# A change to a kernel

A Trainium2 kernel in raw Bass. Each change is traced through the code before it is run; then its result is given, and at the end why.

## The inputs

From the reference program:

~~~python
D_MODEL = 1024
BATCH = 1
SEQ = 256
DEPTH = 2
N_MEM = 256
D_MIX = D_MODEL
CONV_HEADS = 4
CONV_DIM = D_MIX // 4
CONV_WIDTH = 3
REC_HEADS = 4
REC_DIM = D_MIX // 2
REC_HEAD_DIM = REC_DIM // REC_HEADS
REC_EXPAND = 128
REC_FDIM = REC_HEADS * REC_EXPAND
CHUNK = 64
POOL_DIM = D_MIX - CONV_DIM - REC_DIM
POOL_WINDOWS = (2, 4, 8, 16)
POOL_GROUP = POOL_DIM // len(POOL_WINDOWS)
D_IN = 3 * CONV_DIM + 2 * REC_FDIM + 2 * REC_DIM + POOL_DIM
CA_HEADS = 4
CA_HEAD_DIM = D_MODEL // CA_HEADS
D_FF = 2816
ALPHA = (2.0 * DEPTH) ** 0.25
BETA = (8.0 * DEPTH) ** -0.25
LN_EPS = 1e-5
RMS_EPS = 1e-6
GRID_W = 64
CTX_LEN = 256
N_MIXERS = 2
N_HEADS = 8
N_KV_HEADS = 2
HEAD_DIM = D_MODEL // N_HEADS
KV_REP = N_HEADS // N_KV_HEADS
QKV_DIM = (N_HEADS + 2 * N_KV_HEADS) * HEAD_DIM
Q_BLOCK = 128
WINDOW = 128
ROPE_THETA = 10000.0
NEG_INF = -1e30
N_WINDOW_LAYERS = DEPTH // N_MIXERS
PEER_HEADS = 8
PEER_TOPK = 16
N_KEYS = 128
N_EXPERTS = N_KEYS * N_KEYS
PEER_QDIM = 256
def setup_inputs(seed=0):
    out = dict(first_inputs(seed))
    for name, value in second_inputs(seed + 1).items():
        if name != "x":
            out[name + "_2"] = value
    return out
def setup_inputs(seed=0):
    import zlib
    import numpy as np
    out = dict(_drawn_inputs(seed))
    spreads = {}
    factors = {'rec_norm_g': 8.0,
     'pool_scale': 7.025,
     'norm1_gain_2': 8.0,
     'norm2_gain_2': 4.326,
     'q_norm_gain_2': 8.0,
     'k_norm_gain_2': 8.0,
     'attn_sinks_2': 8.0}
    for name, (base, spread) in spreads.items():
        noise = np.random.default_rng([zlib.crc32(name.encode()), seed]).standard_normal(out[name].shape)
        drawn = base * np.exp(spread * noise) if base else spread * noise
        out[name] = __import__('jax').numpy.asarray(drawn.astype(out[name].dtype))
    for name, factor in factors.items():
        out[name] = (out[name] * factor).astype(out[name].dtype)
    return out
~~~

## The kernel

This version passes the check below. Parts that the changes do not touch are left out, as marked.

~~~python
from contextlib import ExitStack, contextmanager
import numpy as np
import concourse.bass as bass
from concourse import mybir
F32 = mybir.dt.float32
BF16 = mybir.dt.bfloat16
U32 = mybir.dt.uint32
U8 = mybir.dt.uint8
ALU = mybir.AluOpType
ACT = mybir.ActivationFunctionType
AX = mybir.AxisListType.X
P = 128
D = 1024
KT = D // P
T = 256
NB = T // P
L = 2
FT = 2816 // P
# ... lines 19 to 29 left out
N_KEYS = 128
N_EXPERTS = N_KEYS * N_KEYS
PEER_H = 8
TOPK = 16
SLOTS = PEER_H * TOPK
LOWEST = -3.0e38
NEG = -1e30
WR = 4
MIX_CHUNKS = 64
ADA_CHUNKS, QKV_CHUNKS, WO_CHUNKS, PQ_CHUNKS = 48, 12, 8, 16
# ... lines 40 to 42 left out
FIRST_ADA = 12
ROW_TILES = ADA_CHUNKS - FIRST_ADA
SECOND_CHUNKS = QKV_CHUNKS + WO_CHUNKS + PQ_CHUNKS
PQ_AT = QKV_CHUNKS + WO_CHUNKS
LAYER_1 = FIRST_ADA + SECOND_CHUNKS
GR = 8
# ... lines 49 to 54 left out
PAIRS = 7
# ... lines 56 to 64 left out
FEW = 8
QUERY_PARTS = (0, 2), (2, 4), (4, 8), (8, 12), (12, 16)
QUERY_BANKS = 0, 1, 0, 1, 0
SCORE_AT = 0, 512, 0, 1024, 1536
LAST_PART = len(QUERY_PARTS) - 1
AHEAD_CHUNKS = QUERY_PARTS[LAST_PART][0]
# ... lines 71 to 73 left out
WO_SLOTS = tuple(42 + 4 * i // 3 for i in range(WO_CHUNKS))
# ... lines 75 to 80 stand in the diff
CTX_RMS, CTX_MEAN, CTX_STD, CTX_NORM, CTX_MOD = (SLOTS + s for s in (20, 24, 28, 32, 34))
# ... lines 82 to 91 left out
MORE_EARLY = FF_SLOTS - sum(SEARCH_DOTS)
# ... lines 93 to 100 stand in the diff
    at, out = 0, {}
# ... lines 102 to 105 left out
AHEAD = dict(chunk_done=WR, gate_done=2, up_done=2, down_done=2, row_used=GR, h_done=1, z_done=1, hidden_done=1)
class Lane:
    def __init__(self, eng, refills=()):
        self.eng, self.refills, self.loops, self.count = eng, refills, [], {}
    def begin(self, name):
        return 0 if name in self.refills else AHEAD.get(name, 0)
    def now(self, sem, back=0):
        v = self.count.setdefault(sem.name, self.begin(sem.name)) - back
        for reg, per in self.loops:
            if per.get(sem.name):
                v = reg * per[sem.name] + v
        return v
    def skip(self, sem, by):
        self.count[sem.name] = self.count.get(sem.name, self.begin(sem.name)) + by
    def next(self, sem, by=1):
        self.skip(sem, by)
        return self.now(sem)
    def adds(self, sem, by=1):
        self.skip(sem, by)
        return by
# ... lines 126 to 136 left out
def program(nc, a, out):
    with ExitStack() as ctx:
        def sems(names):
            return [ctx.enter_context(nc.semaphore(n)) for n in names.split()]
        (consts_in, window_in, vecs_in, first_in, x_mem_masks_in, ctx_in, subk_in) = sems(
            "consts_in window_in vecs_in first_in x_mem_masks_in ctx_in subk_in")
        (chunk_done, gate_done, up_done, down_done) = sems(
            "chunk_done gate_done up_done down_done")
# ... lines 145 to 149 left out
        (layer_vecs, lb_max, lb_exp, eps_set, zeros_set) = sems(
            "layer_vecs lb_max lb_exp eps_set zeros_set")
# ... lines 152 to 161 left out
        (sq2_done, ms2_done, std2_done, norm2_done, mod2_done) = sems(
            "sq2_done ms2_done std2_done norm2_done mod2_done")
# ... lines 164 to 169 left out
        (idx_now_done, row_used, dots_done, gelu_done, pout_done, po_tm_done, x_final) = sems(
            "idx_now_done row_used dots_done gelu_done pout_done po_tm_done x_final")
        (pair_used, dot_done, slot_gelu, slot_gated, diag_done, tail_done, sums_taken, sums_back) = sems(
# ... lines 173 to 175 left out
        (pool_pause, dve_pause, dve_step, stored) = sems(
            "pool_pause dve_pause dve_step stored")
        weights_in = sems(" ".join(f"weights_{s}" for s in range(WR)))
        rows_in = sems(" ".join(f"rows_{s}" for s in range(GR)))
        pairs_in = sems(" ".join(f"pairs_{s}" for s in range(PAIRS)))
# ... lines 181 to 186 stand in the diff
        FF_LANDED = 16 * L * FT
        def sb(name, cols, dt=F32):
            return ctx.enter_context(nc.sbuf_tensor(name, [P, cols], dt))
        def view(tile, at, *dims):
            n = int(np.prod(dims))
            names = [f"d{i}" for i in range(len(dims))]
            if len(dims) == 1:
                return tile[:, at:at + n]
            return tile[:, at:at + n].rearrange(f"p ({' '.join(names)}) -> p {' '.join(names)}",
                                                **dict(zip(names[1:], dims[1:])))
        x_t = view(sb("x_t", KT * T), 0, KT, T)
        mem_tile = sb("mem_t", KT * T)
        mem_t = view(mem_tile, 0, KT, T)
        window = view(mem_tile, 0, NB, T)
        ctx_t = view(sb("ctx_t", KT * T), 0, KT, T)
        h_tm = view(sb("h_tm", NB * D), 0, NB, D)
# ... lines 203 to 205 left out
        pairs = view(ring, 0, PAIRS, 2, D)
        wring = view(sb("wring", WR * D), 0, WR, D)
        keys_t = view(sb("keys_t", GROUPS * 2 * T), 0, GROUPS, 2 * T)
        vals_tile = sb("vals", 4 * T)
        vals = view(vals_tile, 0, 4, GROUPS * P)
# ... lines 211 to 221 stand in the diff
        gains = view(sb("gains", L * 2 * 8 * 2), 0, L, 2, 8, 2)
# ... lines 223 to 239 left out
        arena = sb("arena", 19044)
# ... lines 241 to 243 left out
        ident, mean_d, rot = const("ident"), const("mean_d"), const("rot")
        cos, sin, restart, iota = const("cos"), const("sin"), const("restart"), const("iota")
        rcount = const("rcount", 2, T)
        ALL, FIRST_BLOCK, LAST_BLOCK = slice(0, T), slice(0, P), slice(P, T)
# ... lines 248 to 275 left out
        sq2 = view(arena, 0, KT, T)
        probs = [view(arena, at, REP, 2 * T) for at in (0, 13312)]
        over_sum = [view(arena, 15360 + 512 * i, REP, P) for i in range(2)]
        pscore = [view(arena, 2048 * b, 2 * PEER_H, N_KEYS) for b in range(NB)]
        h2 = view(arena, 2048, KT, T)
        top_i = arena[:, 10240:10368].bitcast(BF16).rearrange("p (j k) -> p j k", k=TOPK)
        place = [arena[:, 10368 + 64 * c:10432 + 64 * c].bitcast(BF16) for c in range(2)]
        top_sc = [view(arena, 10496 + 128 * b, PEER_H, TOPK) for b in range(NB)]
# ... lines 284 to 297 left out
        o_b = qk_n[:, :, FIRST_BLOCK]
# ... lines 299 to 303 left out
        cand = view(arena, 8192, PEER_H, TOPK * TOPK)
        top_v = view(arena, 12288, 2 * PEER_H, TOPK)
        top_iu = arena[:, 12544:12800].bitcast(U32).rearrange("p (j k) -> p j k", k=TOPK)
        cand2 = view(arena, 12800, PEER_H, TOPK * TOPK)
# ... lines 308 to 324 stand in the diff
        @block.sync
# ... lines 326 to 335 stand in the diff
                    with sp.loop(turns, chunk_done=WR, **per) as i:
                        for s in range(WR):
# ... lines 338 to 344 stand in the diff
                    fw[:, ft % 2, part, :],
                    a["ffn"][bass.ds(tile, 1), part, :, :].rearrange("a p c -> (a p) c")).then_inc(
                    ff_in[part][ft % 2], sp.adds(ff_in[part][ft % 2], 16))
# ... lines 348 to 357 stand in the diff
            chunk_loads(a["second_w"], FIRST_ADA, QKV_CHUNKS)
            mod_row_loads(0)
# ... lines 360 to 366 stand in the diff
            eng.wait_ge(mods_done, 5)
# ... lines 368 to 370 left out
            for l in range(L):
                mix_at, row_at = l * MIX_CHUNKS, CTX_MOD_ROWS + 4 * l
                for w in range(2):
# ... lines 374 to 386 left out
                    if w == 0:
# ... lines 388 to 393 stand in the diff
                                  a["second_w"][at + PQ_AT + 2 * i:at + PQ_AT + 2 * i + 2].rearrange(
                                      "a p c -> p a c")).then_inc(query_in[i], 16)
            mod_row_loads(MOD_ROWS - 2)
            chunk_loads(a["second_w"], FIRST_ADA, 2 * WR)
# ... lines 398 to 405 stand in the diff
                eng.wait_ge(out_done, 16 * MOD_ROWS // 2)
# ... lines 407 to 414 stand in the diff
            eng.wait_ge(pair_used, N_PAIRS)
            query_loads(1, LAYER_1 + ADA_CHUNKS, 0, 4)
# ... lines 417 to 424 stand in the diff
                ks = slice(k, k + KT // 2)
                eng.wait_ge(x_final, sp.next(x_final, KT // 2))
                eng.dma_start(out[:, ks, LAST_BLOCK], x_t[:, ks, LAST_BLOCK]).then_inc(stored, 16)
            eng.wait_ge(stored, 48)
        @block.gpsimd
        def _(eng):
            po = Lane(eng, ("row_used",))
            G = nc.gpsimd
            def pause():
                eng.sem_inc(pool_pause, 1)
# ... lines 435 to 487 left out
        def _(eng):
            pe = Lane(eng)
            mm = nc.tensor.matmul
            def chunk(s):
                eng.wait_ge(weights_in[s], pe.next(weights_in[s], 16))
                return wring[:, s, :]
# ... lines 494 to 521 left out
            def mean_of(src, bank, weights, ready, n_ready):
                for k in range(KT):
                    if k % (KT // n_ready) == 0:
                        eng.wait_ge(ready, pe.next(ready))
                    ins = mm(bank, weights, src[:, k, :], start=k == 0, stop=k == KT - 1)
                return ins
# ... lines 528 to 556 left out
# ... lines 557 to 562 stand in the diff
                eng.wait_ge(mod2_done, pe.next(mod2_done))
            def qk_stats(n, g, rope):
# ... lines 565 to 567 left out
                mm(ps_a[:, D:D + 512], mean_d, view(arena, 9216 + 512 * g, 512), start=True, stop=True).then_inc(
                    qk_ms_done, pe.adds(qk_ms_done))
                eng.wait_ge(qkv_taken, pe.next(qkv_taken))
                if rope:
                    if n:
                        eng.wait_ge(rot_taken, pe.next(rot_taken))
                    mm(ps_a[:, D + 512:2 * D], rot, raw_at[g], start=True, stop=True).then_inc(
# ... lines 575 to 588 left out
            def qkv(rope):
# ... lines 590 to 595 stand in the diff
                    mod_row_free()
# ... lines 597 to 667 left out
            def attention(blocks, windowed, units=NB * GROUPS):
# ... lines 669 to 708 left out
# ... lines 709 to 714 stand in the diff
                    nc.tensor.transpose(ps_d[:, 0:2 * ADA_CHUNKS], mod_tm[0:2 * ADA_CHUNKS, :],
                                        ident[0:2 * ADA_CHUNKS, 0:2 * ADA_CHUNKS]).then_inc(ada_done, pe.adds(ada_done))
# ... lines 717 to 747 left out
            def part_scores(l, i):
                eng.wait_ge(pq_taken, pe.next(pq_taken))
                for j in range(*QUERY_PARTS[i]):
# ... lines 751 to 756 stand in the diff
                    ins = mm(ps_b[:, (g % 2) * 512 + t * P:(g % 2) * 512 + (t + 1) * P], w[:, k * P:(k + 1) * P],
                             h2[:, k, cols], start=k == 0, stop=k == KT - 1)
                ins.then_inc(chunk_done, pe.adds(chunk_done))
# ... lines 760 to 787 left out
            def weighted_sums(l):
# ... lines 789 to 829 left out
                def second_block(n):
# ... lines 831 to 843 left out
                    if n in WO_SLOTS:
                        j = WO_SLOTS.index(n)
# ... lines 846 to 856 stand in the diff
                        i = PQ_SLOTS.index(n)
                        if i == 0:
                            for k in range(KT):
                                eng.wait_ge(mod2_done, pe.next(mod2_done))
                            for k in range(KT):
                                ins = nc.tensor.transpose(ps_a[:, D + k * P:D + (k + 1) * P], h2[:, k, LAST_BLOCK],
                                                          ident)
# ... lines 864 to 870 stand in the diff
# ... lines 871 to 914 left out
            eng.sem_inc(chunk_done, AHEAD["chunk_done"])
            eng.sem_inc(gate_done, AHEAD["gate_done"])
            eng.sem_inc(up_done, AHEAD["up_done"])
            eng.sem_inc(down_done, AHEAD["down_done"])
# ... lines 919 to 921 left out
            eng.wait_ge(consts_in, 16)
# ... lines 923 to 929 left out
# ... lines 930 to 935 stand in the diff
            peer_scores()
            eng.wait_ge(x_mem_masks_in, 48)
            eng.wait_ge(zeros_set, 1)
            def feed_forward(h_ready):
# ... lines 940 to 942 left out
                def gate_up(ft, first=False):
                    bank = ps_b[:, (ft % 2) * 512:(ft % 2 + 1) * 512]
# ... lines 945 to 1019 left out
            def h_take(k):
                eng.wait_ge(h_done, pe.next(h_done))
            def h_have(k):
# ... lines 1023 to 1029 stand in the diff
                    odd = (g + 1 if g < 12 else g) % 2
                    bank = ps_b[:, odd * 512:(odd + 1) * 512]
# ... lines 1032 to 1087 left out
                def ca_scores(b):
# ... lines 1089 to 1092 left out
                                     start=c == 0, stop=c == 1)
# ... lines 1094 to 1099 stand in the diff
                        for h in range(CA_H):
# ... lines 1101 to 1114 left out
                acc_groups(ca_o)
# ... lines 1116 to 1126 stand in the diff
                first_scores(l)
# ... lines 1128 to 1131 left out
        def _(eng):
# ... lines 1133 to 1142 left out
            def deviation(cols=ALL):
                eng.wait_ge(ms2_done, ac.next(ms2_done))
                act(std[:, cols], ps_c[:, cols], ACT.Sqrt, bias=eps[:, 1:2]).then_inc(std2_done, ac.adds(std2_done))
            def modulate(l, part, who, cols=ALL):
                for k in range(KT):
                    if k % 2 == 0:
                        eng.wait_ge(norm2_done, ac.next(norm2_done))
                    act(h2[:, k, cols], h2[:, k, cols], ACT.Identity, scale=gains[:, l, part, k, who:who + 1],
                                            bias=mods[:, l, 24 * part + k, who:who + 1]).then_inc(
                                                mod2_done, ac.adds(mod2_done))
            def rms(src, l, part, who, ready=None, cols=ALL):
                squares(src, ready, cols)
                deviation(cols)
                modulate(l, part, who, cols)
# ... lines 1157 to 1284 left out
            def part_scores_take(i):
                c0, c1 = QUERY_PARTS[i]
# ... lines 1287 to 1294 stand in the diff
            def peer_scores(src, l, who):
# ... lines 1296 to 1316 left out
            def weighted_sums(l):
                def second_block(n):
                    if n in ATT_PV:
                        half_weights(pt_b)
                    if n in ATT_OUT:
                        h = ATT_OUT.index(n)
                        half_values(o_b[:, 2 * h:2 * h + 2, :], h % 2)
# ... lines 1324 to 1330 stand in the diff
                                sq2_done, ac.adds(sq2_done))
# ... lines 1332 to 1335 left out
                    if n == B1_TM:
                        eng.wait_ge(tm_done, ac.next(tm_done))
                        for j in range(2):
                            ins = act(h_tm[:, 1, 512 * j:512 * (j + 1)], ps_a[:, D + 512 * j:D + 512 * (j + 1)], ACT.Copy)
# ... lines 1340 to 1346 stand in the diff
                        for j in range(2):
# ... lines 1348 to 1355 left out
                def gelus(n0, n1):
                    for n in range(n0, n1):
                        eng.wait_ge(dot_done, ac.next(dot_done))
# ... lines 1359 to 1415 left out
            eng.sem_inc(h_done, AHEAD["h_done"])
# ... lines 1417 to 1435 left out
            def feed_forward():
                def tile(ft):
                    eng.wait_ge(up_done, ac.next(up_done))
                    act(
                        silu[:, ft % 2, :], ps_b[:, (ft % 2) * 512:(ft % 2) * 512 + T], ACT.Silu).then_inc(
                            silu_done, ac.adds(silu_done))
                tile(0)
                with ac.loop(FT_TURNS, up_done=FT_STEP, silu_done=FT_STEP, hidden_done=FT_STEP):
                    for q in range(FT_STEP):
                        eng.wait_ge(hidden_done, ac.now(hidden_done))
                        tile(q + 1)
                        ac.skip(hidden_done, 1)
                eng.wait_ge(hidden_done, ac.now(hidden_done))
                tile(FT - 1)
                ac.skip(hidden_done, 2)
# ... lines 1451 to 1464 left out
            for l in range(L):
# ... lines 1466 to 1531 left out
                for b in range(NB):
                    if b:
                        eng.wait_ge(co_done, ac.now(co_done))
                    for m in range(NB):
                        eng.wait_ge(cpt_done, ac.next(cpt_done))
                        act(ca_pt[:, m, :, :], (ps_c, ps_d)[m][:, :], ACT.Copy).then_inc(cpt_taken, ac.adds(cpt_taken))
# ... lines 1538 to 1548 left out
# ... lines 1549 to 1556 stand in the diff
# ... lines 1557 to 1564 left out
        def _(eng):
# ... lines 1566 to 1595 left out
            def rms(src, cols=ALL):
                n = cols.stop - cols.start
                eng.wait_ge(std2_done, ve.next(std2_done))
                V.reciprocal(std[:, cols], std[:, cols]).then_inc(dve_step, ve.adds(dve_step))
                eng.wait_ge(dve_step, ve.now(dve_step))
                for j in range(4):
                    V.tensor_tensor(h2[:, 2 * j:2 * j + 2, cols], src[:, 2 * j:2 * j + 2, cols],
                                                         bcast(std[:, cols].unsqueeze(1), 2, n), ALU.mult).then_inc(
                                                             norm2_done, ve.adds(norm2_done))
# ... lines 1605 to 1698 left out
            def best_step(step, values, left, top, at):
                if step == 2:
                    return V.match_replace(left, top[:, 0:8], values, LOWEST)
                src, best = (values, slice(0, 8)) if step < 2 else (left, slice(8, 16))
                if step in (0, 3):
# ... lines 1704 to 1725 stand in the diff
                    V.tensor_copy(stats[:, h0:h1], top_sc[b][:, h0:h1, 0]).then_inc(dve_step, ve.adds(dve_step))
# ... lines 1727 to 1761 left out
                else:
# ... lines 1763 to 1765 left out
                    V.tensor_tensor(sel[3][:, s0:s1], sel[2][:, s0:s1], sel[1][:, s0:s1], ALU.add).then_inc(
# ... lines 1767 to 1780 stand in the diff
                eng.wait_ge(top_exp, ve.next(top_exp))
                V.tensor_reduce(total, top_sc[b][:, h0:h1, :], AX, ALU.add).then_inc(dve_step, ve.adds(dve_step))
# ... lines 1783 to 1837 left out
            def gated_add_block(l, b):
                for k in range(KT):
# ... lines 1840 to 1845 left out
# ... lines 1846 to 1852 stand in the diff
                                bcast(lists[:, :, 1, :].unsqueeze(2), 1, n, n), ALU.add).then_inc(
                                    dve_step, ve.adds(dve_step))
            def first_ids(l, s0, s1, bits):
                n, k = 1 << bits, s1 - s0
                ids = top_i.rearrange("p (h c) a -> p h c a", c=2)
                matches = [o[:, 0:1, s0:s1, 0:n] for o in onehot]
# ... lines 1859 to 1887 left out
            def first_head(l):
# ... lines 1889 to 1922 left out
                V.max(best[:, rest], cand[:, 0, :]).then_inc(dve_step, ve.adds(dve_step))
                V.tensor_copy(stats[:, 0:1], best[:, 0:1]).then_inc(dve_step, ve.adds(dve_step))
                eng.wait_ge(dve_step, ve.now(dve_step))
                V.max_index(at[:, rest], best[:, rest], cand[:, 0, :]).then_inc(dve_step, ve.adds(dve_step))
                eng.wait_ge(dve_step, ve.now(dve_step))
                V.tensor_tensor(top_sc[0][:, 0:1, :], top_sc[0][:, 0:1, :],
                                bcast(stats[:, 0:1].unsqueeze(2), 1, TOPK), ALU.subtract).then_inc(
                                    top_ready, ve.adds(top_ready))
                first_ids(l, FEW, TOPK, 4)
            def weighted_sums(l):
                def dot(n):
# ... lines 1934 to 1942 stand in the diff
                    if n in ATT_OVER:
                        half_over(l, ATT_OVER.index(n), over_b)
# ... lines 1945 to 1958 stand in the diff
# ... lines 1959 to 1971 left out
                for p, (b, h0, h1, after, begin) in enumerate(PEER_PARTS):
                    slots(at, begin)
                    at = begin
                    eng.wait_ge(sc_taken, ve.next(sc_taken, 2 if (b, h0) == (0, 4) else 1))
# ... lines 1976 to 1983 stand in the diff
                            if p == EARLY_PARTS:
# ... lines 1985 to 1997 stand in the diff
# ... lines 1998 to 2001 left out
            def lower_bounds():
                eng.wait_ge(first_in, 16)
                eng.wait_ge(consts_in, 16)
                V.tensor_copy(iota_b[:, :], iota).then_inc(dve_step, ve.adds(dve_step))
# ... lines 2006 to 2135 left out
            def feed_forward(l, w, h, summing):
                at = SLOTS - FF_SLOTS if summing else 0
                hidden_tile(0)
                some_slots(summing, h, at, HEAD_SLOTS, acc_first)
                with ve.loop(FT_TURNS, up_done=FT_STEP, silu_done=FT_STEP, down_done=FT_STEP, hidden_done=FT_STEP,
                             **per_turn) as i:
                    turn_begin(summing, i, at + HEAD_SLOTS)
                    for q in range(FT_STEP):
                        hidden_tile(q + 1)
                        turn_slots(summing, h, q * FT_SLOTS, FT_SLOTS, acc_first)
                    turn_end(summing, i, at + HEAD_SLOTS)
                mod_row_sums(l, w)
                hidden_tile(FT - 1)
                if summing:
                    phase_end(summing, h, acc_first)
# ... lines 2151 to 2186 left out
                        bcast(std[:, :].unsqueeze(1), 2, T), ALU.mult).then_inc(scaled_done, ve.adds(scaled_done))
# ... lines 2188 to 2194 stand in the diff
                    searching_feed_forward()
# ... lines 2196 to 2356 left out
# ... lines 2357 to 2363 stand in the diff
# ... lines 2364 to 2392 left out
    rot = np.zeros((P, P))
# ... lines 2394 to 2412 left out
    masks = [s == u]
    for m in (1, 2, 4, 8, 16, 32, 64):
        masks.append((s // (2 * m) == u // (2 * m)) & (s // m % 2 == 0) & (u // m % 2 == 1))
    consts = np.concatenate([np.asarray(c[n], np.float32).reshape(P, -1) for n in CONSTS], 1)
# ... lines 2417 to 2435 left out
        cb, cc, ch, rq, rf, ri, rg, pu = np.split(x["w_in"][l], np.cumsum([256, 256, 256, 512, 512, 512, 512]), axis=1)
# ... lines 2437 to 2446 left out
    vecs1 = []
# ... lines 2448 to 2460 left out
    consts, masks, window = shape_constants()
    return dict(consts=consts, masks=masks, window=window, vecs1=np.concatenate(vecs1, 1),
                vecs2=np.concatenate([parts[n].reshape(P, -1) for n in SECOND], 1),
                x_t=act(x["x"][0]), mem_t=act(x["mem"][0]), ctx_t=act(x["ctx_2"][0]), ffn=np.concatenate(ffn),
                mix_w=np.concatenate(mixw), second_w=np.concatenate(secw),
                ada_rows=row_chunks(x["ada_w_2"][0][:, FIRST_ADA * P:]),
                c_rows=np.broadcast_to(np.stack([x["c_2"][0], x["c_ctx_2"]]), (P, 2, D)),
# ... lines 2468 to 2483 left out
~~~

## The check

Each version is built for the chip and then run in the instruction-level simulator with its race detector on. The run must end, and the outputs must be finite and agree with the reference within bounds. A version can fail by a data race, a semaphore race, a deadlock, NaN or inf, wrong values, a read of memory that it has not written, or a refusal by the build. The simulator fills memory that was never written with NaN and refuses most reads of bytes that still belong to an earlier tile.

## Change 1, to the kernel above

~~~diff
--- before.py
+++ after.py
@@ -75,6 +75,13 @@
 B1_ADD, B1_MEAN, B1_STD, B1_NORM = 56, 57, 61, 62
 PQ_SLOTS = tuple(63 + 4 * i // 3 for i in range(PQ_CHUNKS))
 B1_TM, B1_SCORES = 63 + LAG, (84, 90)
+BLOCK_CHUNKS = WO_CHUNKS + PQ_CHUNKS
+KEPT_WO = 1, 3, 5, 7
+KEPT_PQ = (1, 4, 7, 10, 13), (1, 3, 5, 7, 9, 11, 13)
+KEPT = [KEPT_WO + tuple(WO_CHUNKS + i for i in kept) for kept in KEPT_PQ]
+RING = [[c for c in range(BLOCK_CHUNKS) if c not in kept] for kept in KEPT]
+RING_WO = WO_CHUNKS - len(KEPT_WO)
+NEAR = 4
 SUMS_OUT, SUMS_BACK = SLOTS + 1, SLOTS + 3
 EARLY_PARTS = 1
 GATED_AT = {1: 0, 2: 1, 3: 1}
@@ -93,8 +100,7 @@
 LATE_DOTS = SLOTS - FF_SLOTS - EARLY_DOTS - 8 * LEVEL_DOTS
 MIX_SUMS = 8, 16, 16
 assert sum(MIX_SUMS) + FF_SLOTS == SLOTS
-CONSTS = dict(ident=128, mean_d=128, rot=128, cos=256, sin=256, rcount=512, restart=256,
-              iota=16)
+CONSTS = dict(ident=128, mean_d=128, rot=128, cos=256, sin=256, iota=16, rcount=512, restart=256)
 FIRST = dict(ln_g=32, ln_b=32, conv_w=6, lb=4, omlb=4, norm_g=4, pool_scale=2, pool_w=256)
 SECOND = dict(ada_b=L * 48, gain1=L * 8, gain2=L * 8, q_gain=L, k_gain=L, sinks=8, c=16)
 def columns(parts):
@@ -181,6 +187,8 @@
         (query_used,) = sems("query_used")
         ff_in = [sems(f"{part}_in_0 {part}_in_1") for part in ("gate", "up", "down")]
         early_in = sems(" ".join(f"early_in_{s}" for s in range(WR)))
+        kept_in, KEPT_LANDED = early_in[0], 16
+        kept_used, KEPT_USED = up_done, AHEAD["up_done"] + L * 2 * FT
         ada_in = sems(" ".join(f"ada_in_{s}" for s in range(GR)))
         ff_done = [gate_done, up_done, down_done]
         query_in = [landed for part in ff_in for landed in part]
@@ -211,11 +219,12 @@
         cc, n_consts = columns(CONSTS)
         fc, n_first = columns(FIRST)
         sc_, n_second = columns(SECOND)
-        consts = sb("consts", n_consts)
-        masks_u32 = sb("masks", 8 * P // 4, U32)
-        masks = masks_u32[:, :].bitcast(U8).rearrange("p (i t) -> p i t", t=P)
-        first = sb("first", L * n_first)
-        cur = sb("cur", n_first)
+        consts = sb("consts", n_consts + 2 * P)
+        masks_u32 = consts[:, n_consts:n_consts + 2 * P].bitcast(U32)
+        masks = consts[:, n_consts:n_consts + 2 * P].bitcast(U8).rearrange("p (i t) -> p i t", t=P)
+        vec_tile = sb("vec_tile", D)
+        first = vec_tile[:, 0:L * n_first]
+        cur = vec_tile[:, L * n_first:(L + 1) * n_first]
         second = sb("second", n_second)
         subk = view(sb("subk", L * 2 * N_KEYS), 0, L, 2, N_KEYS)
         mods = view(sb("mods", L * 48 * 2), 0, L, 48, 2)
@@ -308,17 +317,23 @@
         onehot = [arena[:, at:at + D].bitcast(BF16).rearrange("p (h k a) -> p h k a", k=TOPK, a=TOPK)
                   for at in (8192, 12800)]
         pscore2 = view(arena, 14848, 2 * PEER_H, N_KEYS)
-        products = [view(arena, 16896 + D * i, D) for i in range(2)]
+        products = view(arena, 16896, D)
         ada_row = [view(arena, at, 512) for at in (16896, 18532)]
         mod_row = view(arena, 6144, 512)
         row_acc = view(arena, 6656, 512)
-        mod_tm = view(mem_tile, 6 * T, P)
+        mod_tm = view(mem_tile, 7 * T, P)
         mod_rows = nc.dram_tensor("mod_rows", (2, ADA_CHUNKS * P), F32, kind="Internal").ap()
         ps_a = ctx.enter_context(nc.psum_tensor("ps_a", [P, 2048], F32))
         ps_b = ctx.enter_context(nc.psum_tensor("ps_b", [P, 1024], F32))
         ps_c = ctx.enter_context(nc.psum_tensor("ps_c", [P, 512], F32))
         ps_d = ctx.enter_context(nc.psum_tensor("ps_d", [P, 512], F32))
         acc_t = view(ps_a, 0, KT, T)
+        kept_places = [h2[:, :, LAST_BLOCK], h_tm[:, 1, :].rearrange("p (k c) -> p k c", c=P),
+                       view(arena, 17920, KT, P), view(arena, 9216, KT, P), view(arena, 13824, KT, P),
+                       view(arena, 15872, KT, P), view(mem_tile, 3 * T, KT, P), view(consts, cc["rcount"][0], KT, P),
+                       view(vec_tile, 0, KT, P)] + [ctx_t.rearrange("p k t -> p (k t)")[:, i * D:(i + 1) * D].rearrange(
+                           "p (k c) -> p k c", c=P) for i in range(2)]
+        TABLE_PLACE = 1
         def query_place(l, i):
             return (l * N_PAIRS + 1 + i) % PAIRS
         block = ctx.enter_context(nc.Block())
@@ -326,10 +341,10 @@
         def _(eng):
             sp = Lane(eng, ("chunk_done", "gate_done", "up_done", "down_done"))
             eng.dma_start(second[:, :], a["vecs2"]).then_inc(vecs_in, 16)
-            def chunk_loads(src, at, n):
-                def load(s, row):
-                    eng.wait_ge(chunk_done, sp.next(chunk_done))
-                    eng.dma_start(wring[:, s, :], row).then_inc(weights_in[s], sp.adds(weights_in[s], 16))
+            def load(s, row):
+                eng.wait_ge(chunk_done, sp.next(chunk_done))
+                eng.dma_start(wring[:, s, :], row).then_inc(weights_in[s], sp.adds(weights_in[s], 16))
+            def chunk_loads(src, at, n, first=0):
                 turns = n // WR
                 per = {f"weights_{s}": 16 for s in range(WR)}
                 if turns > 2:
@@ -338,7 +353,7 @@
                             load(s, src[bass.ds(i * WR + (at + s), 1), :, :].rearrange("a p c -> (a p) c"))
                 else:
                     for j in range(n):
-                        load(j % WR, src[bass.ds(at + j, 1), :, :].rearrange("a p c -> (a p) c"))
+                        load((first + j) % WR, src[bass.ds(at + j, 1), :, :].rearrange("a p c -> (a p) c"))
             def ff_loads(tile, ft, part):
                 eng.wait_ge(ff_done[part], sp.next(ff_done[part]))
                 eng.dma_start(
@@ -348,10 +363,10 @@
             chunk_loads(a["second_w"], 0, WR)
             for s in range(WR):
                 eng.dma_start(rows[:, GR - WR + s, :], a["second_w"][WR + s]).then_inc(early_in[s], 16)
-            eng.dma_start(consts[:, :], a["consts"]).then_inc(consts_in, 16)
+            eng.dma_start(consts[:, 0:n_consts], a["consts"]).then_inc(consts_in, 16)
             eng.dma_start(ctx_t, a["ctx_t"]).then_inc(ctx_in, 16)
             chunk_loads(a["second_w"], 2 * WR, FIRST_ADA - 2 * WR)
-            eng.dma_start(first[:, :], a["vecs1"]).then_inc(first_in, 16)
+            eng.dma_start(first, a["vecs1"]).then_inc(first_in, 16)
             eng.dma_start(subk, a["subk"]).then_inc(subk_in, 16)
             def mod_row_loads(i):
                 chunk_loads(a["second_w"], LAYER_1 + WR * ROW_AT[i], WR)
@@ -360,7 +375,7 @@
             chunk_loads(a["second_w"], FIRST_ADA + QKV_CHUNKS, WO_CHUNKS)
             mod_row_loads(1)
             chunk_loads(a["second_w"], FIRST_ADA + PQ_AT, PQ_CHUNKS)
-            eng.dma_start(masks_u32[:, :], a["masks"]).then_inc(x_mem_masks_in, 16)
+            eng.dma_start(masks_u32, a["masks"]).then_inc(x_mem_masks_in, 16)
             eng.dma_start(x_t, a["x_t"]).then_inc(x_mem_masks_in, 16)
             eng.dma_start(mem_t, a["mem_t"]).then_inc(x_mem_masks_in, 16)
             chunk_loads(a["second_w"], FIRST_ADA + PQ_AT, PQ_CHUNKS)
@@ -388,6 +403,18 @@
                         chunk_loads(a["mix_w"], mix_at, MIX_CHUNKS - WR)
                     else:
                         mod_row_loads(row_at + 3)
+            def kept_load(l, at, i):
+                eng.dma_start(kept_places[i], a["second_w"][at + QKV_CHUNKS + KEPT[l][i]].rearrange(
+                    "p (k c) -> p k c", c=P)).then_inc(kept_in, 16)
+            def kept_loads(l, at):
+                for i in range(len(KEPT[l])):
+                    if i != TABLE_PLACE:
+                        kept_load(l, at, i)
+            def ring_loads(l, at):
+                for i, c in enumerate(RING[l]):
+                    load(i % WR, a["second_w"][at + QKV_CHUNKS + c])
+                for _ in range(-len(RING[l]) % WR):
+                    sp.skip(chunk_done, 1)
             def query_loads(l, at, i0, i1):
                 for i in range(i0, i1):
                     eng.dma_start(pairs[:, query_place(l, i), :, :],
@@ -398,8 +425,10 @@
             for done in ff_done:
                 eng.wait_ge(done, AHEAD[done.name] + L * 2 * FT)
             eng.wait_ge(row_used, GR + 4 * SLOTS)
-            query_loads(0, FIRST_ADA, 0, AHEAD_CHUNKS // 2)
-            chunk_loads(a["second_w"], FIRST_ADA + 2 * WR, QKV_CHUNKS - 2 * WR)
+            for i in range(0, AHEAD_CHUNKS // 2, 2):
+                query_loads(0, FIRST_ADA, i, i + 2)
+                if i < QKV_CHUNKS - 2 * WR:
+                    chunk_loads(a["second_w"], FIRST_ADA + 2 * WR + i, 2, i)
             mod_row_loads(MOD_ROWS - 1)
             chunk_loads(a["second_w"], FIRST_ADA + QKV_CHUNKS, WR)
             for out_done in mod_row_out:
@@ -407,8 +436,11 @@
             eng.dma_start(mod_tm[0:2 * ADA_CHUNKS, :], mod_rows.rearrange("c (j t) -> (c j) t", t=P)).then_inc(
                 mod_tm_in, 16)
             chunk_loads(a["second_w"], FIRST_ADA + QKV_CHUNKS + WR, WO_CHUNKS - WR)
+            kept_loads(0, FIRST_ADA)
             chunk_loads(a["second_w"], FIRST_ADA + PQ_AT + AHEAD_CHUNKS, PQ_CHUNKS - AHEAD_CHUNKS)
-            chunk_loads(a["second_w"], FIRST_ADA + QKV_CHUNKS, WO_CHUNKS + PQ_CHUNKS)
+            eng.wait_ge(po_tm_done, 1)
+            kept_load(0, FIRST_ADA, TABLE_PLACE)
+            ring_loads(0, FIRST_ADA)
             chunk_loads(a["second_w"], LAYER_1 + ADA_CHUNKS, 4)
             eng.wait_ge(chunk_done, sp.now(chunk_done))
             eng.dma_start(window, a["window"]).then_inc(window_in, 16)
@@ -417,8 +449,10 @@
             chunk_loads(a["second_w"], LAYER_1 + ADA_CHUNKS + WR, QKV_CHUNKS - WR)
             query_loads(1, LAYER_1 + ADA_CHUNKS, 4, AHEAD_CHUNKS // 2)
             chunk_loads(a["second_w"], LAYER_1 + ADA_CHUNKS + QKV_CHUNKS, WO_CHUNKS)
+            kept_loads(1, LAYER_1 + ADA_CHUNKS)
+            kept_load(1, LAYER_1 + ADA_CHUNKS, TABLE_PLACE)
             chunk_loads(a["second_w"], LAYER_1 + ADA_CHUNKS + PQ_AT + AHEAD_CHUNKS, PQ_CHUNKS - AHEAD_CHUNKS)
-            chunk_loads(a["second_w"], LAYER_1 + ADA_CHUNKS + QKV_CHUNKS, WO_CHUNKS + PQ_CHUNKS)
+            ring_loads(1, LAYER_1 + ADA_CHUNKS)
             eng.wait_ge(x_final, sp.next(x_final, KT + (L * NB - 1) * KT))
             eng.dma_start(out[:, :, FIRST_BLOCK], x_t[:, :, FIRST_BLOCK]).then_inc(stored, 16)
             for k in range(0, KT, KT // 2):
@@ -557,6 +591,12 @@
             def mod_row_free():
                 if pe.now(mod_row_taken):
                     eng.wait_ge(mod_row_taken, pe.now(mod_row_taken))
+            def spare_products(bank, n):
+                for _ in range(n):
+                    mm(bank[:, 0:T], ident, x_t[:, 0, :], start=True, stop=True)
+            def spare_context_products(n):
+                for _ in range(n):
+                    mm(ps_c[:, 0:T], ident, ctx_t[:, 0, :], start=True, stop=True)
             def rms(cols=ALL):
                 mean_of(sq2[:, :, cols], ps_c[:, cols], mean_d, sq2_done, 4).then_inc(ms2_done, pe.adds(ms2_done))
             def mod_ready(k):
@@ -590,6 +630,7 @@
                 def between(g):
                     return lambda: qk_stats(g, g - 1, rope)
                 if rope == 2:
+                    spare_products(ps_d, 6)
                     last_keys_values()
                 else:
                     fm_group(0, ps_b[:, 0:512], h2, mod_ready)
@@ -709,6 +750,8 @@
                 eng.wait_ge(pv_taken, pe.next(pv_taken, 2))
             def first_scores(l):
                 rms(FIRST_BLOCK)
+                if l == 1:
+                    spare_products(ps_d, 6)
                 if l == 0:
                     finish()
                     eng.wait_ge(mod_tm_in, 16)
@@ -751,6 +794,15 @@
                     at = SCORE_AT[i] + (j - QUERY_PARTS[i][0]) * N_KEYS
                     ins = mm(ps_a[:, at:at + N_KEYS], pq_b[:, j, :], subk[:, l, j % 2, :], start=True, stop=True)
                 ins.then_inc(sc_done, pe.adds(sc_done))
+            def block_chunk(l, c, out, src):
+                if c in KEPT[l]:
+                    eng.wait_ge(kept_in, KEPT_LANDED + 16 * sum(len(kept) for kept in KEPT[:l + 1]))
+                    w, used = kept_places[KEPT[l].index(c)], kept_used
+                else:
+                    w, used = chunk(RING[l].index(c) % WR).rearrange("p (k c) -> p k c", c=P), chunk_done
+                for k in range(KT):
+                    ins = mm(out, w[:, k, :], src[:, k, :], start=k == 0, stop=k == KT - 1)
+                ins.then_inc(used, pe.adds(used))
             def query_chunk(g, t, cols):
                 w = chunk(t)
                 for k in range(KT):
@@ -846,11 +898,7 @@
                         if j == 0:
                             eng.wait_ge(s_exp, pe.next(s_exp))
                             eng.wait_ge(pv_taken, pe.next(pv_taken, 2))
-                        w = chunk(j % WR)
-                        for k in range(KT):
-                            ins = mm(ps_a[:, D + j * P:D + (j + 1) * P], w[:, k * P:(k + 1) * P], o_b[:, k, :],
-                                     start=k == 0, stop=k == KT - 1)
-                        ins.then_inc(chunk_done, pe.adds(chunk_done))
+                        block_chunk(l, j, ps_a[:, D + j * P:D + (j + 1) * P], o_b)
                     if n == B1_MEAN:
                         mean_of(sq_b, ps_c[:, LAST_BLOCK], mean_d, sq2_done, 4).then_inc(ms2_done, pe.adds(ms2_done))
                     if n in PQ_SLOTS:
@@ -864,7 +912,11 @@
                             ins.then_inc(tm_done, pe.adds(tm_done))
                         if i % WR == 0 and i >= 2 * WR:
                             eng.wait_ge(pq_taken, pe.next(pq_taken))
-                        query_chunk(i // WR, i % WR, LAST_BLOCK)
+                        at = i // WR % 2 * 512 + i % WR * P
+                        block_chunk(l, WO_CHUNKS + i, ps_b[:, at:at + P], h2[:, :, LAST_BLOCK])
+                        if i == PQ_CHUNKS - 1:
+                            for _ in range(-len(RING[l]) % WR):
+                                eng.sem_inc(chunk_done, pe.adds(chunk_done))
                     if n in B1_SCORES:
                         half = B1_SCORES.index(n)
                         if half == 0:
@@ -930,6 +982,7 @@
             pe.skip(qk_std_done, 1)
             mod_row_part(0, 0, WR)
             mod_row_free()
+            spare_context_products(8)
             attention([0, 1], False)
             acc_groups(o_t)
             eng.wait_ge(subk_in, 16)
@@ -1023,7 +1076,7 @@
                 if k == 0:
                     eng.wait_ge(h_done, pe.now(h_done))
             for l in range(L):
-                feed_forward(h_have)
+                feed_forward(h_take if l else h_have)
                 layer_norm(value_between)
                 def group(g, c, src, ready=None, tm=False):
                     eng.wait_ge(z_done, pe.now(z_done, 1))
@@ -1094,6 +1147,7 @@
                     ins.then_inc(cs_done, pe.adds(cs_done))
                 ca_scores(0)
                 ca_scores(1)
+                spare_products(ps_c, 6)
                 for b in range(NB):
                     eng.wait_ge(cprob_done, pe.next(cprob_done))
                     for m in range(NB):
@@ -1116,11 +1170,14 @@
                 layer_norm(mod_row_between)
                 feed_forward(h_take)
                 layer_norm(mod_row_between)
-                pe.skip(h_done, KT)
+            pe.skip(h_done, KT)
             for l in range(L):
-                rms(LAST_BLOCK if l else ALL)
                 if l == 0:
+                    mean_of(sq2, ps_c[:, 0:T], mean_d, sq2_done, KT).then_inc(ms2_done, pe.adds(ms2_done))
+                    mod_row_free()
                     mod_row_part(1, 0, WR)
+                else:
+                    rms(LAST_BLOCK)
                 qkv(1 + l)
                 block_attention(l)
                 acc_groups(o_t, FIRST_BLOCK, heads_ready)
@@ -1287,8 +1344,12 @@
                 eng.wait_ge(sc_done, ac.next(sc_done))
                 act(pscore[0][:, c0:c1, :], ps_a[:, SCORE_AT[i]:SCORE_AT[i] + (c1 - c0) * N_KEYS], ACT.Copy).then_inc(
                     sc_taken, ac.adds(sc_taken))
-            def query_take(g):
-                eng.wait_ge(chunk_done, ac.next(chunk_done, WR))
+            def query_take(l, g):
+                kept = sum(WO_CHUNKS + i in KEPT[l] for i in range(WR * g, WR * (g + 1)))
+                eng.wait_ge(chunk_done, ac.next(chunk_done, WR - kept))
+                eng.wait_ge(kept_used, ac.next(kept_used, kept))
+                if g == PQ_CHUNKS // WR - 1:
+                    ac.skip(chunk_done, -len(RING[l]) % WR)
                 act(pq_b[:, WR * g:WR * (g + 1), :],
                     ps_b[:, (g % 2) * 512:(g % 2 + 1) * 512].rearrange("p (j t) -> p j t", t=P),
                     ACT.Copy).then_inc(pq_taken, ac.adds(pq_taken))
@@ -1324,7 +1385,8 @@
                     if n in ATT_MAX:
                         half_exps(l, ATT_MAX.index(n), D, probs_b)
                     if n == B1_ADD:
-                        ac.skip(chunk_done, WO_CHUNKS)
+                        ac.skip(chunk_done, RING_WO)
+                        ac.skip(kept_used, len(KEPT_WO))
                         for j in range(4):
                             eng.wait_ge(x_added, ac.next(x_added, 2))
                             act(sq_b[:, 2 * j:2 * j + 2, :], x_t[:, 2 * j:2 * j + 2, LAST_BLOCK], ACT.Square).then_inc(
@@ -1340,7 +1402,7 @@
                         ins.then_inc(tm_taken, ac.adds(tm_taken))
                     for g in range(PQ_CHUNKS // WR):
                         if n == PQ_SLOTS[WR * g + WR - 1] + LAG:
-                            query_take(g)
+                            query_take(l, g)
                     if n - LAG in B1_SCORES:
                         half = B1_SCORES.index(n - LAG)
                         eng.wait_ge(sc_done, ac.next(sc_done))
@@ -1549,8 +1611,8 @@
                 mod_row_take(row_at + 3, 1, mod_row)
             for l in range(L):
                 if l == 0:
-                    eng.wait_ge(h_done, ac.now(h_done))
-                    rms(x_t, 0, 0, 0)
+                    deviation()
+                    modulate(0, 0, 0)
                     mod_row_take(MOD_ROWS - 2, 1, ada_row[0])
                     eng.wait_ge(mod_row_out[1], ac.now(mod_row_out[1]))
                     ac.skip(x_final, KT)
@@ -1704,22 +1766,20 @@
                     return V.max(top[:, best], src)
                 return V.max_index(at[:, best], top[:, best], src)
             places = pos_u[:, 0:SLOTS].rearrange("p (h k) -> p h k", k=TOPK)
-            key_lists = [(pscore[b], pscore2, top_v, top_iu) for b in range(NB)]
-            sum_lists = [(cand, cand2, top_sc[b], places) for b in range(NB)]
-            def sums_of_best(h0, h1):
+            def sums_of_best(h0, h1, lo=0):
                 eng.wait_ge(dve_step, ve.now(dve_step))
                 V.tensor_copy(top_i[:, 2 * h0:2 * h1, :], top_iu[:, 2 * h0:2 * h1, :]).then_inc(
                     dve_step, ve.adds(dve_step))
                 halves = top_v.rearrange("p (h c) a -> p h c a", c=2)
-                V.tensor_tensor(cand[:, h0:h1, :].rearrange("p h (a b) -> p h a b", b=TOPK),
+                V.tensor_tensor(cand[:, h0 - lo:h1 - lo, :].rearrange("p h (a b) -> p h a b", b=TOPK),
                                 bcast(halves[:, h0:h1, 0, :].unsqueeze(3), h1 - h0, TOPK, TOPK),
                                 bcast(halves[:, h0:h1, 1, :].unsqueeze(2), h1 - h0, TOPK, TOPK),
                                 ALU.add).then_inc(dve_step, ve.adds(dve_step))
             ID_PARTS = 5
-            def expert_ids(l, b, part, h0=0, h1=PEER_H, split=False):
+            def expert_ids(l, b, part, h0=0, h1=PEER_H, split=False, lo=0):
                 n, s0, s1 = h1 - h0, h0 * TOPK, h1 * TOPK
                 ids = top_i.rearrange("p (h c) a -> p h c a", c=2)
-                matches = [o[:, h0:h1] for o in onehot]
+                matches = [o[:, h0 - lo:h1 - lo] for o in onehot]
                 flat = [o.rearrange("p h k a -> p (h k) a") for o in matches]
                 eng.wait_ge(dve_step, ve.now(dve_step))
                 if part == 0:
@@ -1767,14 +1827,16 @@
                         dve_step, ve.adds(dve_step))
                     eng.wait_ge(dve_step, ve.now(dve_step))
                     V.tensor_copy(idx[:, b, s0:s1], sel[3][:, s0:s1]).then_inc(idx_done, ve.adds(idx_done))
-            def search_keys(step, b, h0, h1):
+            def search_keys(step, b, h0, h1, lo=0):
                 eng.wait_ge(dve_step, ve.now(dve_step))
                 for j in range(2 * h0, 2 * h1):
-                    best_step(step, *(v[:, j, :] for v in key_lists[b])).then_inc(dve_step, ve.adds(dve_step))
-            def search_sums(step, b, h0, h1):
+                    best_step(step, pscore[b][:, j, :], pscore2[:, j - 2 * lo, :], top_v[:, j, :],
+                              top_iu[:, j, :]).then_inc(dve_step, ve.adds(dve_step))
+            def search_sums(step, b, h0, h1, lo=0):
                 eng.wait_ge(dve_step, ve.now(dve_step))
                 for h in range(h0, h1):
-                    best_step(step, *(v[:, h, :] for v in sum_lists[b])).then_inc(dve_step, ve.adds(dve_step))
+                    best_step(step, cand[:, h - lo, :], cand2[:, h - lo, :], top_sc[b][:, h, :],
+                              places[:, h, :]).then_inc(dve_step, ve.adds(dve_step))
             def gate_experts(b, h0=0, h1=PEER_H):
                 gate = gates[:, b, :].rearrange("p (h k) -> p h k", k=TOPK)[:, h0:h1, :]
                 total, over = stats[:, 8 + h0:8 + h1], stats[:, 16 + h0:16 + h1]
@@ -1846,7 +1908,7 @@
                     V.scalar_tensor_tensor(tokens, ps_a[:, b * D + k * P:b * D + (k + 1) * P],
                                            mods[:, l, 40 + k, 0:1], tokens, ALU.mult, ALU.add).then_inc(
                                                x_final, ve.adds(x_final))
-            few_sums = [cand[:, PEER_H - 1, c * FEW * FEW:(c + 1) * FEW * FEW] for c in range(2)]
+            few_sums = [cand[:, NEAR - 1, c * FEW * FEW:(c + 1) * FEW * FEW] for c in range(2)]
             def pair_sums(out, n):
                 lists = top_v.rearrange("p (h c) a -> p h c a", c=2)[:, 0:1, :, 0:n]
                 V.tensor_tensor(out, bcast(lists[:, :, 0, :].unsqueeze(3), 1, n, n),
@@ -1934,9 +1996,9 @@
                     at = l * N_PAIRS + n
                     arrived = pairs_in[at % PAIRS]
                     eng.wait_ge(arrived, ve.next(arrived, 16))
-                    if at >= 2:
-                        eng.wait_ge(dot_done, ve.now(dot_done, 1))
-                    V.scalar_tensor_tensor(products[n % 2], pairs[:, at % PAIRS, 0, :], 1.0, h_tm[:, n // SLOTS, :],
+                    if at:
+                        eng.wait_ge(dot_done, ve.now(dot_done))
+                    V.scalar_tensor_tensor(products, pairs[:, at % PAIRS, 0, :], 1.0, h_tm[:, n // SLOTS, :],
                                            ALU.mult, ALU.mult, accum_out=dots[:, n % SLOTS:n % SLOTS + 1]).then_inc(
                                                dot_done, ve.adds(dot_done))
                 def second_block(n):
@@ -1945,14 +2007,16 @@
                     if n in ATT_MAX:
                         half_max(l, ATT_MAX.index(n), D)
                     if n == B1_ADD:
-                        eng.wait_ge(chunk_done, ve.next(chunk_done, WO_CHUNKS))
+                        eng.wait_ge(chunk_done, ve.next(chunk_done, RING_WO))
+                        eng.wait_ge(kept_used, ve.next(kept_used, len(KEPT_WO)))
                         for k in range(KT):
                             V.scalar_tensor_tensor(x_t[:, k, LAST_BLOCK], ps_a[:, D + k * P:D + (k + 1) * P],
                                                    mods[:, l, 16 + k, 0:1], x_t[:, k, LAST_BLOCK], ALU.mult,
                                                    ALU.add).then_inc(x_added, ve.adds(x_added))
                     if n == B1_NORM:
                         rms(x_t, LAST_BLOCK)
-                        ve.skip(chunk_done, PQ_CHUNKS)
+                        ve.skip(chunk_done, len(RING[l]) - RING_WO + -len(RING[l]) % WR)
+                        ve.skip(kept_used, len(KEPT_PQ[l]))
                 def slots(n0, n1):
                     for n in range(n0, n1):
                         if n == SLOTS:
@@ -1976,8 +2040,9 @@
                     if p == 0:
                         first_head(l)
                         continue
+                    lo = h0 - h0 % NEAR
                     for step in range(5):
-                        search_keys(step, b, h0, h1)
+                        search_keys(step, b, h0, h1, lo)
                         if GATED_AT.get(p) == step:
                             gate_experts(*PEER_PARTS[p - 1][:3])
                             eng.wait_ge(dve_step, ve.now(dve_step))
@@ -1985,13 +2050,13 @@
                                 eng.wait_ge(tm_taken, ve.next(tm_taken))
                         slots(at, at + after[step])
                         at += after[step]
-                    sums_of_best(h0, h1)
+                    sums_of_best(h0, h1, lo)
                     for step in range(5):
-                        search_sums(step, b, h0, h1)
+                        search_sums(step, b, h0, h1, lo)
                         slots(at, at + after[5 + step])
                         at += after[5 + step]
                     for part in range(ID_PARTS):
-                        expert_ids(l, b, part, h0, h1)
+                        expert_ids(l, b, part, h0, h1, lo=lo)
                         slots(at, at + after[10 + part])
                         at += after[10 + part]
                     if p + 1 not in GATED_AT:
@@ -2188,7 +2253,7 @@
             for l in range(L):
                 eng.wait_ge(h_done, ve.now(h_done))
                 V.tensor_copy(
-                    cur[:, :], first[:, bass.ds(l * n_first, n_first)]).then_inc(layer_vecs, ve.adds(layer_vecs))
+                    cur, first[:, bass.ds(l * n_first, n_first)]).then_inc(layer_vecs, ve.adds(layer_vecs))
                 h_ctx = h_tm[:, l, :]
                 early = MORE_EARLY if l == 0 else 0
                 if l == 0:
@@ -2357,7 +2422,10 @@
                 layer_norm()
                 ve.skip(chunk_done, WR)
                 ve.skip(h_done, 4 * KT)
-            eng.wait_ge(h_done, ve.now(h_done))
+            for k in range(KT):
+                eng.wait_ge(h_done, ve.now(h_done, KT - 1 - k))
+                V.tensor_tensor(sq2[:, k, :], x_t[:, k, :], x_t[:, k, :], ALU.mult).then_inc(
+                    sq2_done, ve.adds(sq2_done))
             for l in range(L):
                 rms(x_t, LAST_BLOCK if l else ALL)
                 if l == 0:
~~~

### Trace

1. Inventory in diff order.
- Constants: KEPT, RING, NEAR=4; CONSTS reordered.
- Semaphores: kept_in aliases early_in[0], kept_used aliases up_done.
- Storage: masks become the tail of consts; first and cur share vec_tile.
- Arena: products drops to one buffer, mod_tm moves to 7T, and eleven kept_places appear.
- sync: `load` lifted out, kept_loads, ring_loads, interleaved query loads, a po_tm_done wait.
- tensor: spare products into ps_d and ps_c, block_chunk, padding sem_inc, h_take for l=1, the first rms opened out, one h_done skip moved.
- scalar: query_take counts, skips; the h_done wait and squares leave.
- vector: `lo` offsets, dot wait, new skips, eight squares.

2. Do the new shapes fit? FIRST sums to 32+32+6+4+4+4+2+256=340, and three copies take 1020 of vec_tile's 1024 columns. Consts: rcount begins at 128·3+256·2+16=912, and rcount 512 + restart 256 + masks 256 = 1024, exactly place 7. The host concatenates `for n in CONSTS`, so its order follows. The masks view is 256 fp32 columns, or 1024 bytes, equal to 8·128. Net SBUF growth is four columns, 16 bytes per partition. The total cannot be formed.

3. Do the search buffers still touch the arena places? With NEAR=4, cand uses 8192..9216, cand2 12800..13824, pscore2 14848..15872, and the onehots 8192..8704 and 12800..13312. The single products ends at 17920. Places 3, 4, 5 and 2 start at 9216, 13824, 15872 and 17920, all disjoint from these. few_sums sits in cand[:, 3], inside. For a part starting at 4, lo=4, so head 4 uses index 0. PEER_PARTS is left out, so a part crossing a multiple of four cannot be excluded here.

4. Are older users of the places finished? ada_row[1], 18532..19044, crosses place 2, but sync waits `out_done` to 16·MOD_ROWS/2 before kept_loads(0). probs[1] and over_sum cross places 4 and 5. The preceding WO loads wait for first-block WO products, which follow that attention. h_tm[:,1] waits `po_tm_done`. Place 6 is mem_tile 768..1792, below mod_tm at 1792..1920. ctx_t is taken only at l=1, since layer 0 has nine kept chunks. The second block's attention buffers are left out.

5. Are places overwritten while holding weights? Place 0 is h2's LAST_BLOCK, rewritten by the vector rms at B1_NORM. That rms needs std2_done, from a mean that follows all WO products. Place 1 is rewritten at B1_TM after tm_done. pscore[1], 2048..4096, covers h2 only when scores are taken later. Layer 1's kept loads sit behind layer-1 WO loads, whose chunk_done waits prove PE past layer 0.

6. Can kept_in be met early? It stood at 16. Layer 0 adds 9·16, and its wait is 160; layer 1 adds 11·16, and its wait is 336. Only totals are awaited, and layer 1's loads come after layer 0's uses. Mixing several DMAs in one semaphore therefore leaves no ambiguous partial count.

7. Does up_done keep its counts? All four feed-forwards end at AHEAD+L·2·FT, and sync waits for exactly that before any kept load, so a kept increment cannot satisfy that wait. Layer 0: scalar skips 4 at B1_ADD, then takes 1, 2, 1, 1 = five. Vector waits 4 and skips 5. These agree with block_chunk.

8. chunk_done, layer 0: the ring is 15. Scalar skips 4, takes 3, 2, 3, 3, then skips 1: 16. Vector takes 4 and skips 11+1. sync loads 15 and skips 1. PE adds 15, plus one sem_inc. Layer 1: 13+3. Slots run 0..14 mod 4, so the next load at slot 0 stays aligned.

9. Can the padding increment stand in for chunk 15? `eng.sem_inc(chunk_done, ...)` directly follows the last matmul group. The Trainium skill's PSUM page warns that a sequencer-only increment may fire when earlier matmuls are merely dispatched. If it overtook, scalar's last wait would be filled by 14 real increments and the pad, and sync's slot-2 load could pass one chunk early. No printed wait separates them. Whether this builder's sem_inc takes that form, or retires behind the matmul in PE's queue, does not show. A possible semaphore race remains open.

10. h_done and squares. Vector waits `ve.now(h_done, KT - 1 - k)` per k before reading x_t[:, k] and raises sq2_done eight times. PE takes eight through `mean_of(..., KT)`. Scalar's deviation then waits ms2_done, covering the removed h_done wait. PE's l=1 feed-forward uses h_take, eight increments, replacing the l=0 skip; the final skip remains. Whether another alias lies over sq2 during that overlap is in left-out lines.

11. Spare products. Operands ident and x_t or ctx_t are fp32 SBUF with a 256-column output, legal for one bank. ps_c in the context phase follows mod_row_free. At first_scores(1), x_t has been squared, since rms came first, and LAST_BLOCK is not updated until B1_ADD. For ps_d, the last readers are partly left out.

12. sync order: query loads 0..6 are covered by i=0, 2, 4, and the four remaining QKV chunks go to slots 0, 1, 2, 3. The po_tm_done wait follows the PQ loads that first-block scoring needs, so no cycle appears. A single products buffer now waits the immediately preceding dot_done, which closes its write-after-write.

13. Weighing: counts, places and lifetimes balance wherever printed. The riskiest new access is the layer-0 kept load into the arena, closed by the `mod_row_out` waits and the WO chunk_done waits. The one open fault is step 9's padding increment, possible rather than certain. A pass is forecast, with a semaphore race as the main alternative.

Verdict before the run: it passes the check (chance of passing: 60 in 100).

### Result

The version failed with a semaphore race.

~~~text
SemaphoreRace: PE (I-8098) increments semaphore 107:chunk_done from 279 to 280 and is not ordered after SP (I-966)'s wait for it >= 278, which can be met by PE (I-8082) (incremented it to 278) and also by this update: on hardware the wait may pass after either.
~~~

## Trying a fix

Step 9 found this. PE's I-8098 is layer 0's padding `sem_inc`, 279 to 280, unordered behind I-8082's matmul increment to 278, which SP's I-966 awaits. PE must first wait until `chunk_done` reaches 279; one wait there also covers layer 1's three pads.

~~~diff
--- before.py
+++ after.py
@@ -916,4 +916,5 @@
                         block_chunk(l, WO_CHUNKS + i, ps_b[:, at:at + P], h2[:, :, LAST_BLOCK])
                         if i == PQ_CHUNKS - 1:
+                            eng.wait_ge(chunk_done, pe.now(chunk_done))
                             for _ in range(-len(RING[l]) % WR):
                                 eng.sem_inc(chunk_done, pe.adds(chunk_done))
~~~

The wait names PE's own running count, 279 in layer 0, so every matmul increment has landed before a pad is issued. It needs only matmuls already issued, so it adds no cycle, and all lane counts and storage stay unchanged. The main risk is a second fault hidden behind this one, in the arena aliases, the spare products or the layer 1 kept loads, whose neighbours are partly left out. Chance of passing: 72 in 100.

The patched version passed the check.

The run confirms that the wait before the pad removes the reported race and that nothing else in the check fails; the patched version was not run on a chip. The patch cures the fault and keeps the pad. It also holds PE's later instructions until its last ring group has completed. "PE must first wait" is too strong: SP could instead wait for the real increments, with no pad. Layer 0 is inferred from the counts.

## Why change 1 failed

The deciding rule is on the Trainium skill's PSUM page: a sequencer-only increment waits for earlier matmuls to be dispatched, not completed. The pad can thus fill a count that PQ 14 owes, and SP may overwrite slot 1 while PQ 14 still reads it. On a chip, PQ 14 could then use wrong weights; this was not run there.

Before the change the block had 24 ring chunks, a multiple of `WR`, and each raised the count from its own matmul, in order.

The trace in hindsight. Step 9 reached the mechanism but left it open: "Whether this builder's sem_inc takes that form, or retires behind the matmul in PE's queue, does not show." The printed call settles enough: `eng.sem_inc` is a separate instruction with no `.then_inc` on a matmul, which that page calls not a completion signal. Nothing printed ordered it after the matmuls.

Step 9 named scalar's last wait and the slot-2 load. Of these two only the slot-2 load's hazard follows by the same arithmetic, and the pair reported is the slot-1 load's wait, with thirteen real ring increments and the pad. In the patched version the wait before the pad covers all of them.

Step 8 counted 15 + 1 = 16 correctly, yet equal totals say nothing about when the pad lands. Step 13 then called the fault possible rather than certain and forecast a pass, although a race checker needs only the possibility.

To carry over. When a change pads a semaphore count with a standalone increment on the engine whose matmuls raise it, treat the pad as able to land before those matmuls complete unless a wait or an explicit drain orders it after them, and test each wait it could then fill early; balanced totals do not clear it.
